# A change to a kernel

A Trainium2 kernel in raw Bass. Each change is traced through the code before it is run; then its result is given, and at the end why.

## The inputs

From the reference program:

~~~python
D_MODEL = 1024
BATCH = 1
SEQ = 1024
DEPTH = 1
N_MEM = 256
A_HEADS = 4
A_HEAD_DIM = 64
A_V_DIM = 2 * A_HEAD_DIM
B_GROUPS = ((128, 1), (512, 4), (2048, 16))
B_HEADS_PER_GROUP = 4
B_HEAD_DIM = 128
C_HEADS = 4
C_HEAD_DIM = 128
N_BRANCHES = 3
BRANCH_WIDTH = 512
D_FF = -(-8 * D_MODEL // (3 * 256)) * 256
Q_BLOCK = 128
EPS = 1e-6
ALIBI_MAX_BIAS = 8.0
A_QK_COLS = A_HEADS * 2 * A_HEAD_DIM
A_V_COLS = A_HEADS * A_V_DIM
B_COLS = len(B_GROUPS) * B_HEADS_PER_GROUP * B_HEAD_DIM
C_Q_COLS = C_HEADS * C_HEAD_DIM
IN_SIZES = (A_QK_COLS, A_QK_COLS, A_V_COLS, B_COLS, B_COLS, B_COLS, C_Q_COLS)
D_IN = sum(IN_SIZES)
DEPTH_2 = 2
MEM_LEN = 256
HEAD_DIM = 64
N_MIX_HEADS = D_MODEL // HEAD_DIM
N_MEM_HEADS = 4
N_TOK_HEADS = N_MIX_HEADS - N_MEM_HEADS
TOK_WIDTH = N_TOK_HEADS * HEAD_DIM
MEM_WIDTH = N_MEM_HEADS * HEAD_DIM
MIX_WIDTH = TOK_WIDTH + MEM_WIDTH
Q_LORA = 384
KV_LORA = 256
QK_NOPE = 64
QK_ROPE = 32
V_DIM = HEAD_DIM
QK_DIM = QK_NOPE + QK_ROPE
CONV_W = 4
def setup_inputs(seed=0):
    out = dict(first_inputs(seed))
    for name, value in second_inputs(seed + 1).items():
        if name != "x":
            out[name + "_2"] = value
    return out
def setup_inputs(seed=0):
    import zlib
    import numpy as np
    out = dict(_drawn_inputs(seed))
    spreads = {}
    factors = {'norm_mix': 3.367,
     'b_gate': 8.0,
     'a_q_norm': 5.952,
     'a_k_norm': 6.366,
     'a_lambda_k1': 8.0,
     'a_lambda_q2': 8.0,
     'a_subln': 6.578,
     'b_q_norm': 8.0,
     'b_k_norm': 8.0,
     'mem_norm': 8.0,
     'c_q_norm': 8.0,
     'c_k_norm': 8.0,
     'norm_ffn': 3.95,
     'mem_2': 3.108,
     'mla_q_norm_2': 8.0,
     'mla_w_uq_2': 2.713,
     'mla_kv_norm_2': 8.0,
     'lru_conv_b_2': 6.271,
     'lru_b_rgate_2': 64.0,
     'lru_b_igate_2': 64.0,
     'w_mem_kv_2': 2.995,
     'ln_g_2': 3.972,
     'ln_b_2': 3.506}
    for name, (base, spread) in spreads.items():
        noise = np.random.default_rng([zlib.crc32(name.encode()), seed]).standard_normal(out[name].shape)
        drawn = base * np.exp(spread * noise) if base else spread * noise
        out[name] = __import__('jax').numpy.asarray(drawn.astype(out[name].dtype))
    for name, factor in factors.items():
        out[name] = (out[name] * factor).astype(out[name].dtype)
    return out
~~~

## The kernel

This version passes the check below. Parts that the changes do not touch are left out, as marked.

~~~python
import math
from contextlib import ExitStack
import numpy as np
import concourse.bass as bass
from concourse import mybir
from concourse.alu_op_type import AluOpType as ALU
F = mybir.dt.float32
R = mybir.dt.float32r
I32 = mybir.dt.int32
ACT = mybir.ActivationFunctionType
AX = mybir.AxisListType
T = 1024
# ... lines 13 to 24 left out
POOL_ROWS = (("w_out_2", 0, 0), ("w_out_2", 512, 0), ("w_out_2", 1024, 0), ("w_out_2", 1536, 0), ("w_out_2", 1024, 512))
# ... lines 26 to 28 left out
def weight_plan():
    plan, extra = [], {}
    def add(*parts):
        plan.append(list(parts))
# ... lines 33 to 59 left out
    for c in range(4):
        if c % 2:
            extra[len(plan)] = c // 2
# ... lines 63 to 82 left out
    for c in range(4):
        if c >= 2:
            extra[len(plan)] = c - 2
        add(("w_out_2", c % 2 * 512, 4, [(c // 2 * 512, 512)]))
# ... lines 87 to 90 left out
    for c in range(4):
        if c >= 2:
            extra[len(plan)] = c - 2
        add(("w_out_2", 1024 + c % 2 * 512, 4, [(c // 2 * 512, 512)]))
    return plan, extra
# ... lines 96 to 113 left out
        self.full, self.read, self.before = (filled, use), (drained, use), (drained, use - 1)
# ... lines 115 to 140 left out
        self.e, self.seen, self.step, self.steps, self.last = e, {}, step, 0, (step, 0)
    def wait_ge(self, sem, value):
        if self.seen.get(sem.name, 0) < value:
            self.seen[sem.name] = value
            self.e.wait_ge(sem, value)
# ... lines 146 to 148 left out
    def sig(self, signal):
        self.last = signal
        return signal[0]
    def inner(self):
        self.steps += 1
        self.last = (self.step, self.steps)
        return self.step
def build(nc, d):
    plan, extra = weight_plan()
    sizes = [sum(part_size(p) for p in parts) for parts in plan]
# ... lines 159 to 162 left out
    with ctx:
# ... lines 164 to 168 left out
        def signal(name, by=1):
# ... lines 170 to 172 left out
        def emit(kind, r=None):
# ... lines 174 to 177 left out
            return nc.alloc_sbuf_tensor_at(name, [128] + list(shape), dtype, offset=BASE + off)
        ident = at("ident", [128], F, 0)
        cols = at("cols", [NCOL], F, 512)
        stats = at("stats", [448], F, 512 + 4 * NCOL)
        assert 512 + 4 * NCOL + 4 * 448 <= 7 * KB, NCOL
        RAW = 7 * KB
        SPL = RAW + 16 * KB
        H = SPL + 32 * KB
        REST = H + 64 * KB
        END = 229368 - BASE
        raw = [at(f"raw{i}", [2048], F, RAW + 8 * KB * i) for i in range(2)]
        whi = [at(f"whi{i}", [2048], R, SPL + 16 * KB * i) for i in range(2)]
        wlo = [at(f"wlo{i}", [2048], R, SPL + 16 * KB * i + 8 * KB) for i in range(2)]
        hhi = at("hhi", [8, T], R, H)
        hlo = at("hlo", [8, T], R, H + 32 * KB)
        def rest(name, shape, dtype, off):
            n = 4 * int(np.prod(shape))
            assert REST + off + n <= END, (name, REST + off + n - END)
            return at(name, shape, dtype, REST + off)
        every = [(ctx.enter_context(nc.psum_tensor(f"ps{i}", [128, 512], F)), semaphore(f"filled{i}"),
                  semaphore(f"drained{i}"), [0]) for i in range(8)]
        DB_ALL, DB_TWO = Banks(every, (0, 1, 2, 3, 4, 7)), Banks(every, (0, 1))
        DB = DB_ALL
        SB = Banks(every, (2, 3, 4))
        TB_TWO, TB_THREE = Banks(every, (5, 6)), Banks(every, (4, 5, 6))
        TB = TB_TWO
        DB_OB = Banks(every, (0, 1, 7))
        SB2 = Banks(every, (2, 3))
        OB2 = Banks(every, (4, 7))
        DB_FOUR = Banks(every, (0, 1, 4, 7))
        def col(name, i=0, n=None):
            o, m = COLS[name]
            return cols[:, o + i:o + i + (m if n is None else n)]
        def load(name, dst, src, *after):
            r = Rec()
            r.dst, r.src, r.after, r.landed = dst, src, flat(*after), signal("ld_" + name, 16)
            emit("load", r)
            return r.landed
        def store(name, dst, src, *after, scattered=False):
            r = Rec()
            r.scattered = scattered
            r.dst, r.src, r.after, r.landed = dst, src, flat(*after), signal("st_" + name, 16)
            emit("store", r)
            return r.landed
        ws = {"loaded": 0, "split": 0, "used": 0}
        raw_free, spl_free, spl_done = [[], []], [[], []], {}
        ring, n = {}, 0
        for i in range(len(plan)):
            if i not in extra:
                ring[i] = n % 2
                n += 1
        extra_bufs, extra_free = [None, None], [[], []]
        w_todo, w_eager = [], [False]
        def w_load():
            i = ws["loaded"]
            if i >= len(plan):
                return
            ws["loaded"] += 1
            r = Rec()
            r.buf, r.n, r.raw_free = i % 2, sizes[i], flat(raw_free[i % 2])
            r.src = d["W"][starts[i]:starts[i + 1]].rearrange("(p n) -> p n", p=128)
            r.landed = signal(f"raw{i % 2}", 16)
            emit("w_load", r)
        def bufs_of(i):
            return extra_bufs[extra[i]] if i in extra else (whi[ring[i]], wlo[ring[i]])
        def w_split():
            i = ws["split"]
            if i >= len(plan) or (i in extra and not extra_bufs[extra[i]]):
                return
            ws["split"] += 1
# ... lines 248 to 253 stand in the diff
            def part(o):
                r = Rec()
# ... lines 256 to 263 stand in the diff
                spl_done[i] = r.lo_done
                emit("w_split", r)
                if o + step >= n:
                    raw_free[b] = [r.lo_done]
                    w_load()
            for o in range(0, n, step):
                w_todo.append((i, lambda o=o: part(o)))
            if w_eager[0]:
                w_pump(i)
        def w_pump(chunk=-1):
            if w_todo and chunk < 0:
                w_todo.pop(0)[1]()
            while w_todo and w_todo[0][0] <= chunk:
                w_todo.pop(0)[1]()
        def open_extra(name, x, hi, lo, *free):
            extra_bufs[x] = (rest(f"xhi_{name}{x}", [2048], R, hi), rest(f"xlo_{name}{x}", [2048], R, lo))
            extra_free[x] = flat(*free)
            assert extra[ws["split"]] == x
            w_split()
            w_pump(ws["split"])
        class Chunk:
            def __init__(self):
                self.i = ws["used"]
                ws["used"] += 1
                if self.i == 0:
                    w_split()
                w_pump(self.i)
                self.split = spl_done[self.i]
                self.bufs = bufs_of(self.i)
            def part(self, j):
                o = sum(part_size(p) for p in plan[self.i][:j])
                p = plan[self.i][j]
                n = part_size(p)
                return tuple(w[:, o:o + n].rearrange("p (k c) -> p k c", k=p[2]) for w in self.bufs)
            def done(self, full):
                if self.i in ring:
                    spl_free[ring[self.i]] = [full]
                    w_split()
        pend = []
        def tick():
            for g in list(pend):
                if next(g, 0) == 0:
                    pend.remove(g)
        def views(pair, cut):
            return tuple((lambda k, w=w: w[:, k, cut]) for w in pair)
        hpair = (hhi, hlo)
        def sl(a, n):
            return slice(a, a + n)
        def split_half(src, scale, k, hf, *free):
            r = Rec()
            cut = sl(512 * hf, 512)
            r.src, r.hi, r.lo, r.scale = src[:, k, cut], hhi[:, k, cut], hlo[:, k, cut], scale
            r.free = flat(*free)
            r.hi_done, r.lo_done = signal("rows_hi"), signal("rows_lo")
            emit("rows_split", r)
            return r.lo_done
        def mm3(place, out, lhs, rhs, nk, split, *operands, last=True, blocks=None, start=True, stop=True):
            r = Rec()
            r.place, r.out, r.lhs, r.rhs, r.last = place, out, lhs, rhs, last
            r.blocks, r.start, r.stop = blocks or [(k, None) for k in range(nk)], start, stop
            r.split, r.operands = split, flat(*operands)
            emit("mm3", r)
            w_pump()
            return place.full
        st_n = [0]
        def stat(n):
            if st_n[0] + n > 384:
                st_n[0] = 0
            o = st_n[0]
            st_n[0] += n
# ... lines 334 to 354 left out
        def row_T(src, t, ready, dst=None, unmix=False):
# ... lines 356 to 361 left out
            for q0 in range(0, nk, 4):
# ... lines 363 to 365 left out
                r.hi, r.lo = hi_t[:, q0:q0 + nb, cut], lo_t[:, q0:q0 + nb, cut]
                r.hi_done = signal("turned_hi")
# ... lines 368 to 398 left out
        w_split()
# ... lines 400 to 502 left out
        class Att:
# ... lines 504 to 606 left out
            def steps(self, units, lag_t, fill=None, fill_n=0, lag_v=1):
                n = len(units)
                for i in range(n + lag_t + lag_v + 1):
# ... lines 610 to 620 left out
                    while turns:
                        for g in list(turns):
                            if next(g, 0) == 0:
# ... lines 624 to 633 left out
                    if fill is not None:
                        for _ in range(fill_n(i) if callable(fill_n) else fill_n):
                            next(fill, None)
# ... lines 637 to 797 left out
        def projV0(j):
# ... lines 799 to 814 left out
            for s in range(2):
                by_tok = by_token(bV0[s][:, 0:T])
                for hf in range(2):
# ... lines 818 to 822 left out
                    next(turning, None)
# ... lines 824 to 832 left out
        for n in range(3):
            next(later_c)
# ... lines 835 to 876 left out
        def a_fills():
            for part in (projA(1), projA(2), projV(2), projA(3)):
                yield from part
            for n in range(16):
                yield next(fillB)
# ... lines 882 to 898 left out
        def gates():
            for g in GATE_ORDER:
                first = g == GATE_ORDER[0]
                def split_out():
                    for c in range(4):
                        r = Rec()
                        r.src, r.hi, r.lo = orw[:, c, :], ohi[:, c, :], olo[:, c, :]
                        if g == 1:
                            r.src = r.src.rearrange("p (r i m) -> p r m i", r=4, i=2)
                            r.hi, r.lo = [x.rearrange("p (r m i) -> p r m i", r=4, i=2) for x in (r.hi, r.lo)]
                        r.free = flat(gm["load"][c // 2], b_read, gm["branch"])
                        r.hi_done, r.lo_done = signal("out_hi"), signal("out_lo")
                        emit("out_split", r)
                    osp[:] = [r.lo_done]
# ... lines 913 to 1044 left out
        def b_fills():
            for j in range(4):
                fill = near_fill(j)
                some = (3, 3, 3, 2, 2, 2, 2, 2, 2, 3) if j else (2,) * 8
                for n in some:
                    for _ in range(n):
                        next(fill, None)
# ... lines 1052 to 1058 left out
                for n in range(8):
                    for _ in range(2 if j == 1 and n > 3 else 1):
                        next(fill, None)
# ... lines 1062 to 1066 left out
            for n in range(12):
                if n == 7:
                    gm["load"].append(load("out0", orw[:, 2:4, :], d["outs"][0][:, 2:4, :], t_outA, b_units[63].s_full))
                if n in (4, 9):
                    next(gate_gen)
# ... lines 1072 to 1080 left out
        next(gate_gen)
# ... lines 1082 to 1166 left out
        def f_half(ch, strip, f_free, hf, made):
# ... lines 1168 to 1178 left out
            r.tanh, r.hi_done, r.lo_done = signal("f_tanh"), signal("f_hi"), signal("f_lo")
            r.hi, r.lo = fh[:, cut], fl[:, cut]
            emit("silu", r)
            scr.free[r.si] = [r.lo_done]
            made.append(r.lo_done)
# ... lines 1184 to 1338 left out
        def gate_half_strip(ch, s, w0, hf, *free):
            return next(gate_half(ch, s, w0, hf, (0, 8), *free))
# ... lines 1341 to 1466 left out
        def first_proj():
            for n in range(4):
                yield next(proj0)
            for place in kr_turns():
                kr_places.append(place)
                yield
                yield next(proj0)
# ... lines 1474 to 1509 left out
        def y_split(hf, ks, free_of):
            for k in ks:
                y_rows[k, hf] = split_half(gT, 0.5 / ALPHA, k, hf, free_of(k))
        m_steps = attM.steps(us, lag_t=2, fill=fills_m(), fill_n=1, lag_v=2)
        for i, _ in enumerate(m_steps):
            if i - len(us) in (0, 1, 2):
                y_split(0, [i - len(us)], lambda k: [pairs[k][-1].fin, us[-1].s_full, pairs[4][-1].v_full, q_turned[0]])
# ... lines 1517 to 1524 left out
        def out_ln(layer, res, t_res, made, free, after, home):
# ... lines 1526 to 1532 left out
            y_split(1, (0, 1, 2, 3), made)
            open_extra(f"ln{layer}", 1, 0, 8 * KB, read(0, 1, 2, 3))
            y_split(1, (6, 7, 4, 5), made)
# ... lines 1536 to 1567 left out
        y_split(0, (3, 4, 6, 7, 5), made_of)
# ... lines 1569 to 1600 left out
        attL = Att([x[:, :] for x in lE] + [col("q_norm", 0, 256)], [x[:, :] for x in lPT] + [col("lam"), col("q_norm", 256, 256)],
                   [x[:, :] for x in lO], SB2, DB_FOUR, together=True, paired=True)
        for s_ in (attL.E, attL.PT, attL.O):
            s_.free = [[c_dead, m_fin, free1, ln_tok[7]] for _ in s_.bufs]
        mem_us = mem_units(kv[0], qm_tok, t_kv1b)
        att_steps = attL.steps(mem_us, 2, lag_v=2)
        DB = DB_FOUR
        def dense_half(ch, part, hf):
            p = DB.take()
            m = mm3(p, p.ps[:, :], views(ch.part(part), slice(0, 128)), views(hpair, sl(hf * 512, 512)), 8, ch.split)
            return p, m
        def decay(L):
            L.a_done, L.t_done = signal("decay_a"), signal("decay_t")
            emit("decay_exp", L)
            L.root = signal("decay_root")
            emit("decay_root", L)
            yield
            emit("decay_in", L)
            yield
            L.out = signal("lru_out")
            emit("lru_scan", L)
            g_tok[L.s] = L.out
        y_made = lambda k: [mem_us[-1].fin if k > 5 else g_tok[k], h_free]
        left = iter(())
        t_pad = t_pad0
        lru_prev = free1
        for s in range(6):
            L = Rec()
            L.s, L.conv = s, []
            ch = Chunk()
            for hf in range(2):
                r = Rec()
                r.place, m = dense_half(ch, 0, hf)
                r.dst, r.free = up[:, 3 + hf * 512:515 + hf * 512], flat(t_pad, free1)
                evac(r.place, [(r.dst, r.place.ps[:, :])], r.free)
                drain(left)
                c = Rec()
                c.s, c.up_ready, c.conv = s, r.place.read, signal("conv")
                c.cut, c.at = sl(hf * 512, 512), hf * 512
                emit("conv", c)
                L.conv.append(c.conv)
                next(att_steps, None)
            t_pad = c.conv
            prev = flat(g_tok[s - 1] if s else free1)
            for hf in range(2):
                r = Rec()
                r.place, m = dense_half(ch, 1, hf)
                r.o, r.free, r.tanh = gg[:, hf * 512:hf * 512 + 512], prev, signal("g_tanh")
                emit("gate_strip", r)
                next(att_steps, None)
            ch.done(m)
            if s == 5:
                h_free = [m]
                y_split(0, (0, 1), y_made)
                w_pump(ws["split"])
            for gi, (dst, bias) in enumerate(((rg, ex), (ig, zq))):
                for hf in range(2):
                    r = Rec()
                    r.cut = slice(hf * 512, hf * 512 + 512)
                    r.place, r.w, r.conv, r.free = DB.take(), lw[:, s, gi, :], L.conv[hf], prev
                    r.dst, r.bias = dst[:, r.cut], bias[:, s:s + 1]
                    emit("lru_gate", r)
                    L.gates = r.place.read
                    m = r.place.full
                next(att_steps, None)
            next(att_steps, None)
            L.ig_done = signal("lru_in")
            emit("lru_in", L)
            left = decay(L)
            if s == 5:
# ... lines 1671 to 1679 stand in the diff
        t_rh1 = {t: load(f"h1b{t}", x1b[:, t, :], d["h1"][:, t, :], h1_st[7], l_dead) for t in range(8)}
        def out_row(t, done):
            store("out", d["out"][t * 128:(t + 1) * 128, :], x1b[:, t, :], done)
        out_ln(1, x1b, t_rh1, y_made, l_dead, out_row,
               [mem_us[-1].v_full, mem_us[-1].fin, mem_us[-1].s_full])
        while pend:
            tick()
        out_stores = [counted_to for counted_to in ((sems["st_" + k], counted["st_" + k]) for k in
                                                   ("out", "h1", "x2", "kv1", "outB"))] + t_outC + t_outA
        block = ctx.enter_context(nc.Block())
        @block.sync
        def _(e):
            w = Waits(e, None)
            for kind, r in work:
                if kind == "w_load":
                    w.wait_each(r.raw_free)
                    e.dma_start(raw[r.buf][:, 0:r.n], r.src).then_inc(r.landed[0], 16)
                elif kind == "load":
                    w.wait_each(r.after)
                    e.dma_start(r.dst, r.src).then_inc(r.landed[0], 16)
                elif kind == "store":
                    w.wait_each(r.after)
                    e.dma_start(r.dst, r.src, allow_slow_non_contiguous=r.scattered).then_inc(r.landed[0], 16)
            for stored in out_stores:
                w.wait_ge(*stored)
        @block.tensor
        def _(e):
            w = Waits(e, None)
            def mm3_run(r):
                (lh, ll), (rh, rl) = r.lhs, r.rhs
                n = 3 * len(r.blocks)
                m = 0
                for k, made in r.blocks:
                    if made:
                        w.wait_ge(*made)
                    for a, b in ((lh(k), rh(k)), (lh(k), rl(k)), (ll(k), rh(k))):
                        x = e.matmul(r.out, a, b, start=(r.start and m == 0), stop=(r.stop and m == n - 1))
                        m += 1
                return x
            def turn(place, blocks, rows=128):
                for j, b in enumerate(blocks):
                    x = e.transpose(place.ps[0:rows, j * 128:(j + 1) * 128], b, ident[:, :])
                return x
            for kind, r in work:
                if kind == "mm3":
                    w.wait_ge(*r.place.before)
                    w.wait_ge(*r.split)
                    w.wait_each(r.operands)
                    x = mm3_run(r)
                    if r.last:
                        x.then_inc(r.place.full[0], 1)
                elif kind == "row_T":
                    w.wait_ge(*r.place.before)
                    w.wait_ge(*t_ident)
                    w.wait_each(r.ready)
                    turn(r.place, [r.src[:, j * 128:(j + 1) * 128] for j in range(r.nb)]).then_inc(r.place.full[0], 1)
                elif kind == "v_turn":
                    w.wait_ge(*r.place.before)
                    w.wait_ge(*r.strip)
                    for x, (o, n) in enumerate(r.cuts):
                        y = e.transpose(r.place.ps[0:n, x * 128:(x + 1) * 128], r.buf[:, o:o + n], ident[:, :])
                    y.then_inc(r.place.full[0], 1)
                elif kind == "qk_turn":
                    w.wait_ge(*r.turned.before)
                    w.wait_ge(*r.scaled)
                    turn(r.turned, [r.nb[:, j * 128:(j + 1) * 128] for j in range(2)]).then_inc(r.turned.full[0], 1)
                elif kind == "scores":
                    for p in r.parts:
                        w.wait_ge(*p.place.before)
                        w.wait_each(p.u.qk_ready)
                    o = 0
                    for b in range(len(r.parts[0].blocks)):
                        n = r.parts[0].blocks[b][1].shape[-1]
                        for p in r.parts:
                            x = e.matmul(p.place.ps[:, o:o + n], *p.blocks[b], start=True, stop=True)
                            if b == len(p.blocks) - 1:
                                x.then_inc(p.place.full[0], 1)
                        o += n
                elif kind == "prob":
                    w.wait_ge(*r.place.before)
                    w.wait_each(r.ready)
                    for j, (o, n) in enumerate(r.u.cuts[r.q0:r.q0 + r.k]):
                        x = e.transpose(r.place.ps[0:n, j * 128:(j + 1) * 128], r.u.E[:, o:o + n], ident[:, :])
                    x.then_inc(r.place.full[0], 1)
                elif kind == "value":
                    w.wait_ge(*r.v_place.before)
                    w.wait_each(r.pt_read)
                    w.wait_each(r.v_ready)
                    for j in range(r.nblk):
                        x = e.matmul(r.v_place.ps[:, 0:r.ew], r.PT[:, j * 128:(j + 1) * 128], r.V[j],
                                     start=(j == 0), stop=(j == r.nblk - 1))
                    x.then_inc(r.v_place.full[0], 1)
                elif kind == "feature_value":
                    w.wait_ge(*r.v_place.before)
                    w.wait_each(r.pt_read)
                    w.wait_each(r.v_ready)
                    for j, (_, n) in enumerate(r.cuts):
                        x = e.matmul(r.v_place.ps[:, 0:128], r.V[j], r.PT[0:n, j * 128:(j + 1) * 128],
                                     start=(j == 0), stop=(j == r.nblk - 1))
                    x.then_inc(r.v_place.full[0], 1)
                elif kind == "pair_value":
                    w.wait_ge(*r.v_place.before)
                    w.wait_each(r.v_ready)
                    for j in range(r.nblk):
                        for s, u in enumerate((r.mate, r)):
                            x = e.matmul(r.v_place.ps[64 * s:64 * s + 64, 0:128], u.V[j], u.PT[:, j * 128:(j + 1) * 128],
                                         start=(j == 0), stop=(j == r.nblk - 1))
                    w.wait_ge(*r.spread)
                    e.transpose(r.v_place.ps[:, 128:256], r.o, ident[:, :]).then_inc(r.v_place.full[0], 1)
                elif kind == "fin_T":
                    w.wait_ge(*r.f_place.before)
                    w.wait_ge(*r.v_place.read)
                    turn(r.f_place, [r.o]).then_inc(r.f_place.full[0], 1)
                elif kind == "kr_turn":
                    w.wait_ge(*r.place.before)
                    w.wait_ge(*r.rotated)
                    turn(r.place, [kr96[:, r.q0 + j, :] for j in range(4)], 96).then_inc(r.place.full[0], 1)
                elif kind == "mq_turn":
                    w.wait_ge(*r.place.before)
                    w.wait_ge(*r.rotated)
                    turn(r.place, r.src, 96).then_inc(r.place.full[0], 1)
                elif kind == "lru_gate":
                    w.wait_ge(*r.place.before)
                    w.wait_ge(*r.conv)
                    w.wait_ge(*t_lw)
                    e.matmul(r.place.ps[:, :], r.w, xc[:, r.cut], start=True, stop=True).then_inc(r.place.full[0], 1)
        @block.scalar
# ... lines 1807 to 1813 stand in the diff
                    e.activation(r.hi, r.raw, ACT.Copy).then_inc(w.sig(r.hi_done), 1)
                elif kind == "row_sq":
                    w.wait_ge(*w.last)
                    w.wait_each(r.loaded)
                    e.activation(r.junk, r.src, ACT.Square, accum_out=r.ss).then_inc(w.sig(r.summed), 1)
                elif kind == "row_T":
                    w.wait_ge(*w.last)
                    w.wait_ge(*r.place.full)
                    pv = r.place.ps[:, 0:r.nb * 128].rearrange("p (k c) -> p k c", k=r.nb)
                    e.activation(r.hi, pv, ACT.Copy).then_inc(w.sig(r.hi_done), 1)
                elif kind == "small":
                    w.wait_ge(*w.last)
                    w.wait_ge(*lam_sum)
                    e.activation(lsum[:, 2:4], lsum[:, 0:2], ACT.Exp).then_inc(w.sig(lam_exp), 1)
                elif kind == "qk_square":
                    w.wait_ge(*w.last)
                    w.wait_ge(*r.place.read)
                    w.wait_each(r.sq_free)
                    e.activation(r.sq, r.nb, ACT.Square).then_inc(w.sig(r.squared), 1)
                elif kind == "qk_out":
                    w.wait_ge(*r.turned.full)
                    w.wait_ge(*t_small)
                    for x, (dst, gain, _) in enumerate(r.outs):
                        v = r.turned.ps[:, x * 128:(x + 1) * 128]
                        if len(dst.shape) == 3:
                            v = v.rearrange("p (m i) -> p m i", i=2)
                        w.wait_ge(*w.last)
                        w.wait_each(r.frees[x])
                        a = e.activation(dst, v, ACT.Copy, scale=gain)
                        a.then_inc(w.sig(r.turned.read) if x else w.inner(), 1)
                elif kind == "evac":
                    w.wait_ge(*r.place.full)
                    w.wait_each(r.free)
                    for x, (dst, src) in enumerate(r.dsts):
                        w.wait_ge(*w.last)
                        a = e.activation(dst, src, ACT.Copy)
                        a.then_inc(w.sig(r.place.read) if x == len(r.dsts) - 1 else w.inner(), 1)
                elif kind == "v_turn":
                    w.wait_ge(*w.last)
                    w.wait_ge(*r.place.full)
                    n, rows = 128 * len(r.cuts), r.cuts[0][1]
                    dst = r.buf[0:rows, r.at:r.at + n]
                    e.activation(dst, r.place.ps[0:rows, 0:n], ACT.Copy).then_inc(w.sig(r.place.read), 1)
                elif kind == "exp":
                    w.wait_ge(*w.last)
                    w.wait_ge(*r.scored)
                    e.activation(r.e, r.e, ACT.Exp, bias=r.nm, scale=-1.0, accum_out=r.den).then_inc(w.sig(r.done), 1)
                elif kind == "prob" and not r.by_dve:
                    w.wait_ge(*w.last)
                    w.wait_ge(*r.place.full)
                    w.wait_each(r.u.PT_free)
                    dst = r.u.PT[:, r.q0 * 128:(r.q0 + r.k) * 128]
                    e.activation(dst, r.place.ps[:, 0:r.k * 128], ACT.Copy).then_inc(w.sig(r.place.read), 1)
                elif kind == "o_square":
                    w.wait_ge(*w.last)
                    w.wait_ge(*r.v_place.full)
                    w.wait_each(r.O_free)
                    w.wait_ge(*r.mixed)
                    e.activation(r.o, r.v_place.ps[:, 0:128], ACT.Square, scale=r.r0, accum_out=r.ss).then_inc(w.sig(r.summed), 1)
                elif kind == "fin_T":
                    w.wait_ge(*w.last)
                    w.wait_ge(*r.f_place.full)
                    w.wait_each(r.oT_after)
                    if r.og is not None:
                        w.wait_ge(*t_small)
                        e.activation(r.oT, r.f_place.ps[:, 0:128], ACT.Copy, scale=r.og).then_inc(w.sig(r.f_place.read), 1)
                    else:
                        e.activation(r.oT, r.f_place.ps[:, 0:128], ACT.Copy).then_inc(w.sig(r.f_place.read), 1)
                elif kind == "out_split":
                    w.wait_ge(*w.last)
                    w.wait_each(r.free)
                    e.activation(r.hi, r.src, ACT.Copy).then_inc(w.sig(r.hi_done), 1)
# ... lines 1886 to 1899 left out
                elif kind == "rows_split":
                    w.wait_ge(*w.last)
                    w.wait_each(r.free)
                    e.activation(r.hi, r.src, ACT.Copy, scale=r.scale).then_inc(w.sig(r.hi_done), 1)
                elif kind == "silu":
# ... lines 1905 to 1911 left out
                    e.activation(r.hi, r.t[:, :], ACT.Copy, scale=0.5).then_inc(w.sig(r.hi_done), 1)
# ... lines 1913 to 1966 left out
        def _(e):
# ... lines 1968 to 1971 left out
            def lo_of(r, src):
                e.tensor_tensor(r.lo, src, r.hi.bitcast(F), ALU.subtract).then_inc(w.sig(r.lo_done), 1)
            def rotate(x1_, x2_, o1, o2, w1_, w2_, done):
# ... lines 1975 to 1978 left out
                e.tensor_tensor(o1, w1_[0], w1_[1], ALU.subtract).then_inc(w.inner(), 1)
                w.wait_ge(*w.last)
                e.tensor_tensor(o2, w2_[0], w2_[1], ALU.add).then_inc(w.sig(done) if done else w.inner(), 1)
            def angles():
# ... lines 1983 to 1992 left out
                for out, shift in ((rt[2][:, :, :], 0.0), (rt[3][:, :, :], 0.25)):
                    inner(lambda: e.tensor_scalar(k, a, 1.0 / (2.0 * math.pi), shift, ALU.mult, ALU.add))
                    inner(lambda: e.tensor_scalar(k, k, MAGIC, None, ALU.add))
                    inner(lambda: e.tensor_scalar(k, k, MAGIC, None, ALU.subtract))
# ... lines 1997 to 2029 left out
            for kind, r in work:
                if kind == "w_split" and not r.by_pool:
                    w.wait_ge(*w.last)
                    w.wait_ge(*r.hi_done)
                    lo_of(r, r.raw)
# ... lines 2035 to 2039 left out
                elif kind == "row_T":
                    w.wait_ge(*w.last)
                    w.wait_ge(*r.hi_done)
                    pv = r.place.ps[:, 0:r.nb * 128].rearrange("p (k c) -> p k c", k=r.nb)
                    e.tensor_tensor(r.lo, pv, r.hi.bitcast(F), ALU.subtract).then_inc(w.sig(r.place.read), 1)
                elif kind == "small":
# ... lines 2046 to 2053 left out
                    inner(lambda: e.tensor_tensor(nlam, lsum[:, 3:4], lsum[:, 2:3], ALU.subtract))
# ... lines 2055 to 2132 left out
                elif kind == "b_weights":
                    (nm, ns), (fm, fs), (wn, wf) = r.near, r.far, r.w
                    w.wait_each(r.ready)
                    inner(lambda: e.tensor_tensor(wf, nm, fm, ALU.subtract))
# ... lines 2137 to 2150 left out
                elif kind == "out_split":
                    w.wait_ge(*w.last)
                    w.wait_ge(*r.hi_done)
# ... lines 2154 to 2165 left out
                elif kind == "rows_split":
                    w.wait_ge(*w.last)
                    w.wait_ge(*r.hi_done)
                    x = e.scalar_tensor_tensor(r.lo, r.src, r.scale, r.hi.bitcast(F), ALU.mult, ALU.subtract)
                    x.then_inc(w.sig(r.lo_done), 1)
# ... lines 2171 to 2175 left out
                elif kind == "silu":
# ... lines 2177 to 2184 left out
                    w.wait_ge(*r.hi_done)
                    x = e.scalar_tensor_tensor(r.lo, t, 0.5, r.hi.bitcast(F), ALU.mult, ALU.subtract)
                    x.then_inc(w.sig(r.lo_done), 1)
                elif kind == "m2_split":
                    w.wait_ge(*w.last)
                    w.wait_ge(*m2_hi)
                    e.tensor_tensor(m2l[:, :, :], m2r[:, :, :], m2h[:, :, :].bitcast(F), ALU.subtract).then_inc(w.sig(m2_lo), 1)
# ... lines 2192 to 2200 left out
                    w.wait_ge(*r.read)
                    a, b = [mq[:, :, :].rearrange("p t (s c) -> p t s c", s=2)[:, :, :, o:o + 16] for o in (64, 80)]
                    for out, x_, cs_ in zip(rt2, (a, b, a, b), (cs, sn, sn, cs)):
                        w.wait_ge(*w.last)
                        e.tensor_tensor(out, x_, per_head(cs_), ALU.mult).then_inc(w.inner(), 1)
                elif kind == "q_rotated":
                    a, b = [mq[:, :, :].rearrange("p t (s c) -> p t s c", s=2)[:, :, :, o:o + 16] for o in (64, 80)]
                    w.wait_ge(*w.last)
                    e.tensor_tensor(a, rt2[0], rt2[1], ALU.subtract).then_inc(w.inner(), 1)
                    w.wait_ge(*w.last)
                    e.tensor_tensor(b, rt2[2], rt2[3], ALU.add).then_inc(w.sig(r.done), 1)
                elif kind == "gate_strip":
                    w.wait_ge(*w.last)
                    w.wait_ge(*r.tanh)
                    e.scalar_tensor_tensor(r.o, r.o, 1.0, r.place.ps[:, :], ALU.add, ALU.mult).then_inc(w.sig(r.place.read), 1)
                elif kind == "pair_mul":
                    w.wait_ge(*w.last)
                    w.wait_ge(*r.v_place.full)
                    w.wait_each(r.g_ready)
                    inner(lambda: e.tensor_tensor(r.gate, r.v_place.ps[:, 128:256], r.gate, ALU.mult))
                    w.wait_ge(*w.last)
                    e.tensor_tensor(r.gate, r.v_place.ps[:, 0:128], r.gate, ALU.mult).then_inc(w.sig(r.v_place.read), 1)
                elif kind == "ln_add":
                    w.wait_ge(*w.last)
                    w.wait_ge(*r.place.full)
                    w.wait_ge(*r.before)
                    x = e.tensor_tensor_reduce(out=r.o, in0=r.place.ps[:, :], in1=r.o, scale=ALPHA, scalar=0.0,
                                               op0=ALU.add, op1=ALU.add, accum_out=r.sum)
                    x.then_inc(w.sig(r.place.read), 1)
                elif kind == "ln_stats":
                    w.wait_ge(*w.last)
                    x = e.tensor_scalar(r.sum0, r.sum0, r.sum1, -1.0 / T, ALU.add, ALU.mult)
                    x.then_inc(w.sig(r.mean), 1)
                    w.wait_each(r.loaded)
                    w.wait_each(r.free)
                    inner(lambda: e.scalar_tensor_tensor(lcen[:, :], r.r, r.sum0, r.g, ALU.add, ALU.mult))
                elif kind == "ln_apply":
                    w.wait_ge(*r.rstd)
                    w.wait_ge(*w.last)
                    e.scalar_tensor_tensor(r.r, lcen[:, :], r.ss, r.b, ALU.mult, ALU.add).then_inc(w.sig(r.done), 1)
                elif kind == "lru_small":
                    lru_consts()
                elif kind == "lru_pad":
                    pad_up()
                elif kind == "conv":
                    s, o = r.s, xc[:, r.cut]
                    w.wait_ge(*w.last)
                    w.wait_ge(*r.up_ready)
                    e.tensor_scalar(o, up[:, r.at:r.at + 512], col("conv_w", 4 * s, 1), col("conv_b", s, 1),
                                    ALU.mult, ALU.add).then_inc(w.inner(), 1)
                    for k in range(1, 4):
                        w.wait_ge(*w.last)
                        x = e.scalar_tensor_tensor(o, up[:, r.at + k:r.at + k + 512], col("conv_w", 4 * s + k, 1), o, ALU.mult, ALU.add)
                        x.then_inc(w.sig(r.conv) if k == 3 else w.inner(), 1)
                elif kind == "lru_in":
                    w.wait_ge(*w.last)
                    w.wait_ge(*r.gates)
                    e.scalar_tensor_tensor(ig[:, :], ig[:, :], 1.0, xc[:, :], ALU.add, ALU.mult).then_inc(w.sig(r.ig_done), 1)
                elif kind == "decay_in":
                    w.wait_ge(*r.root)
                    inner(lambda: e.scalar_tensor_tensor(tv[:, :], av[:, :], 1.0, tv[:, :], ALU.add, ALU.mult))
                    inner(lambda: e.tensor_tensor(tv[:, :], tv[:, :], ig[:, :], ALU.mult))
                elif kind == "lru_scan":
                    inner(lambda: e.tensor_tensor_scan(hs[:, :], av[:, :], tv[:, :], 0.0, ALU.mult, ALU.add))
                    w.wait_ge(*w.last)
                    w.wait_ge(*y_free)
                    e.tensor_tensor(gT[:, r.s, :], gg[:, :], hs[:, :], ALU.mult).then_inc(w.sig(r.out), 1)
        @block.gpsimd
        def _(e):
            w = Waits(e, semaphore("pool_step"))
# ... lines 2271 to 2276 stand in the diff
                    w.wait_each(r.free)
                    e.tensor_copy(r.hi, r.raw).then_inc(w.inner(), 1)
                    w.wait_ge(*w.last)
                    e.tensor_tensor(r.lo, r.raw, r.hi.bitcast(F), ALU.subtract).then_inc(w.sig(r.lo_done), 1)
                elif kind in ("row_sq", "qk_sum", "o_square", "ln_stats"):
                    n = r.ss.shape[-1]
                    w.wait_ge(*w.last)
                    w.wait_ge(*r.summed)
                    e.tensor_scalar(r.ss, r.ss, 1.0 / r.ss_n, EPS, ALU.mult, ALU.add).then_inc(w.inner(), 1)
                    w.wait_ge(*w.last)
                    w.wait_ge(*t_hn)
                    e.tensor_tensor(r.ss, r.ss, half_neg[:, 0:n], ALU.pow).then_inc(w.sig(r.rstd), 1)
                elif kind == "kr":
                    w.wait_ge(*w.last)
                    w.wait_each(kr_free)
                    e.memset(kr96[:, :, 0:64], 0.0).then_inc(w.sig(kr_set), 1)
def tables():
    p = np.arange(128)[:, None]
    dist = np.concatenate([np.abs(4 * (np.arange(A_TAB)[None, :] - 129 - p) + c) for c in range(4)], axis=1).astype(np.float32)
    tab_a = -dist
    sb = (2.0 ** (-8.0 * np.arange(1, 13) / 12)).reshape(3, 4)
    tab_b = []
    for j in range(4):
        row = []
        for i, g in ((0, 0), (0, 1), (0, 2), (1, 1), (1, 2)):
            c = np.arange(B_TAB[g])[None, :]
            if g == 0:
                dd = c - 64 - p
                ok = np.abs(dd) <= 64
            elif g == 1:
                sub = 2 * (c % 128 - p) + c // 128 - i
                dd, ok = 4 * sub, np.abs(sub) <= 64
            else:
                dd, ok = 8 * (c - p), (c - p) % 2 == 0
            row.append(np.where(ok, -sb[g, j] * np.abs(dd) * math.sqrt(128.0), NEG))
        tab_b.append(np.concatenate(row, axis=1))
    tab_b = np.stack(tab_b).astype(np.float32)
    tab_m = np.where(np.arange(512)[None, :] - 384 <= p, 0.0, NEG).astype(np.float32)
    return tab_a, tab_b, tab_m
def kernel(**inputs):
    import concourse.bacc as bacc
    from concourse.bass_utils import run_bass_kernel_spmd
    a = {k: np.asarray(v) for k, v in inputs.items()}
    mats = {
        "w_mem_kv": a["w_mem_kv"][0], "w_in": a["w_in"][0], "w_gate": a["w_gate"][0],
        "w_branch": a["w_branch"][0].reshape(1536, 1024), "w_out": a["w_out"][0], "w_ffn_gate": a["w_ffn_gate"][0],
        "w_ffn_up": a["w_ffn_up"][0], "w_ffn_down": a["w_ffn_down"][0], "w_mem_kv_2": a["w_mem_kv_2"].reshape(2048, 512),
        "mla_w_in_2": a["mla_w_in_2"][0], "mla_w_uq_2": a["mla_w_uq_2"][0], "mla_w_ukv_2": a["mla_w_ukv_2"][0],
        "w_out_2": a["w_out_2"].reshape(2048, 1024), "lru_w_in_2": a["lru_w_in_2"][0],
    }
    stream = []
    for parts in weight_plan()[0]:
        row = []
        for name, r0, nk, cut in parts:
            w = np.concatenate([mats[name][r0:r0 + nk * 128, c:c + n] for c, n in cut], axis=1)
            row.append(w.reshape(nk, 128, -1).transpose(1, 0, 2).reshape(128, -1))
        stream.append(np.concatenate(row, axis=1).reshape(-1))
    rows = lambda v: np.broadcast_to(v.reshape(1, -1), (128, v.size))
    feat = lambda v: v.reshape(-1, 128).T
    vec = {
        "a_q_norm": np.tile(a["a_q_norm"].reshape(64, 1), (2, 1)), "a_k_norm": np.tile(a["a_k_norm"].reshape(64, 1), (2, 1)),
        "a_subln": a["a_subln"].reshape(128, 1), "b_q_norm": a["b_q_norm"].reshape(128, 1),
        "b_k_norm": a["b_k_norm"].reshape(128, 1), "c_q_norm": a["c_q_norm"].reshape(128, 1),
        "c_k_norm": a["c_k_norm"].reshape(128, 1), "b_gate": feat(a["b_gate"]),
        "lam": rows(np.concatenate([a["a_lambda_q1"], a["a_lambda_k1"], a["a_lambda_q2"], a["a_lambda_k2"]], axis=1)),
        "q_norm": rows(a["mla_q_norm_2"]), "kv_norm": rows(a["mla_kv_norm_2"]),
        "conv_w": a["lru_conv_w_2"][0].reshape(4, 6, 128).transpose(2, 1, 0).reshape(128, 24),
        "conv_b": feat(a["lru_conv_b_2"]), "b_r": feat(a["lru_b_rgate_2"]), "b_i": feat(a["lru_b_igate_2"]),
        "lru_lam": feat(a["lru_lambda_2"]),
        "inv_freq": rows((np.float32(10000.0) ** (-np.arange(16, dtype=np.float32) / np.float32(16))).astype(np.float32)),
# ... lines 2347 to 2372 left out
~~~

## The check

Each version is built for the chip and then run in the instruction-level simulator with its race detector on. The run must end, and the outputs must be finite and agree with the reference within bounds. A version can fail by a data race, a semaphore race, a deadlock, NaN or inf, wrong values, a read of memory that it has not written, or a refusal by the build. The simulator fills memory that was never written with NaN and refuses most reads of bytes that still belong to an earlier tile.

## Change 1, to the kernel above

~~~diff
--- before.py
+++ after.py
@@ -248,6 +248,7 @@
             b, n = i % 2, sizes[i]
             free = flat(extra_free[extra[i]]) if i in extra else flat(spl_free[ring[i]])
             h, l = bufs_of(i)
+            lo_pool = plan[i][0][0] == "w_out_2"
             by_pool = i >= POOL_FROM and plan[i][0][0] in POOL_SPLITS or \
                 (*plan[i][0][:2], plan[i][0][3][0][0]) in POOL_ROWS
             step = -(-n // (POOL_PARTS if by_pool else SPLIT_PARTS) // 32) * 32
@@ -256,8 +257,8 @@
                 cut = slice(o, min(o + step, n))
                 r.raw, r.hi, r.lo, r.free = raw[b][:, cut], h[:, cut], l[:, cut], free
                 r.loaded = (semaphore(f"raw{b}"), 16 * (i // 2 + 1))
-                r.by_pool = by_pool
-                if by_pool:
+                r.by_pool, r.lo_pool = by_pool, by_pool and lo_pool
+                if by_pool and not lo_pool:
                     r.lo_done = signal("w_pool")
                 else:
                     r.hi_done, r.lo_done = signal("w_hi"), signal("w_lo")
@@ -1671,9 +1672,10 @@
                 y_split(0, (2, 3), y_made)
             next(left)
         drain(att_steps)
-        y_split(0, (4, 6, 7), y_made)
+        next(left)
+        y_split(0, [4], y_made)
         drain(left)
-        y_split(0, [5], y_made)
+        y_split(0, (6, 7, 5), y_made)
         m_fin = [mem_us[-1].fin, g_tok[5]]
         l_dead = flat(mem_us[-1].v_full, m_fin, mem_us[-1].s_full)
         DB = DB_ALL
@@ -1807,7 +1809,7 @@
         def _(e):
             w = Waits(e, semaphore("act_step"))
             for kind, r in work:
-                if kind == "w_split" and not r.by_pool:
+                if kind == "w_split" and (r.lo_pool or not r.by_pool):
                     w.wait_ge(*w.last)
                     w.wait_ge(*r.loaded)
                     w.wait_each(r.free)
@@ -2271,6 +2273,10 @@
             for kind, r in work:
                 if kind == "half_neg":
                     e.memset(half_neg, -0.5).then_inc(w.sig(t_hn), 1)
+                elif kind == "w_split" and r.lo_pool:
+                    w.wait_ge(*w.last)
+                    w.wait_ge(*r.hi_done)
+                    e.tensor_tensor(r.lo, r.raw, r.hi.bitcast(F), ALU.subtract).then_inc(w.sig(r.lo_done), 1)
                 elif kind == "w_split" and r.by_pool:
                     w.wait_ge(*w.last)
                     w.wait_ge(*r.loaded)
~~~

### Trace

1. The diff in order.
- Hunk 1 adds a flag `lo_pool`, true when chunk `i` starts with `w_out_2`.
- Hunk 2 sets `r.lo_pool = by_pool and lo_pool`. A chunk with both flags no longer signals `w_pool`; it takes `w_hi` and `w_lo`. Touched: `raw[b]`, the hi and lo split buffers, `spl_done`, `raw_free`.
- Hunk 3 advances `left` once before `y_split(0, [4])`, drains it, then splits 6, 7, 5. Touched: `hhi`, `hlo`, `gT`, `tv`, `av`, `rows_hi`, `rows_lo`.
- Hunk 4 lets ScalarE make hi for `lo_pool` chunks.
- Hunk 5 adds a GpSimd branch that makes lo alone.

2. Which chunks change engine? The two `w_out_2` loops give (row, column) pairs (0,0), (512,0), (0,512), (512,512) and then (1024,0), (1536,0), (1024,512), (1536,512). `POOL_ROWS` names (0,0), (512,0), (1024,0), (1536,0) and (1024,512). `POOL_SPLITS` and `POOL_FROM` are left out. If `POOL_SPLITS` does not name `w_out_2`, which the explicit row list suggests, then (0,512), (512,512) and (1536,512) stay on the ScalarE and VectorE path with `r.by_pool` false and `r.lo_pool` false.

3. Is each part handled exactly once per engine? For a `lo_pool` part, ScalarE enters through `r.lo_pool or not r.by_pool`. VectorE tests `not r.by_pool` and skips. GpSimd meets the `r.lo_pool` branch before the `r.by_pool` branch. One hi and one lo result. For a plain by-pool part, `r.lo_pool` is False, so ScalarE skips and GpSimd does both; its `w_pool` signal matches. For a VectorE part, `r.lo_pool` is `False and ...`, a defined value. No increment is missing or doubled.

4. Are the new operands legal? GpSimd subtracts `r.hi.bitcast(F)` from `r.raw` into `r.lo`, all SBUF, the same instruction that the older branch issues. ScalarE runs the same Copy as on other chunks. The 32-multiple slices are unchanged. No PSUM operand reaches GpSimd.

5. Does GpSimd need `r.free` and `r.loaded`? The new branch waits only on `r.hi_done`. ScalarE waits `r.loaded` and `r.free` before the activation that raises `w_hi`, so both facts come along with it. `w_hi` has ScalarE as its only incrementer, in queue order with `w.wait_ge(*w.last)` between instructions. That side closes.

6. Who increments `w_lo`? VectorE does through `lo_of(r, ...)`: `.then_inc(w.sig(r.lo_done), 1)`. GpSimd now does too, with the same `r.lo_done` from `signal("w_lo")`. The tokens are cumulative counts in emission order, so a token of value v means "the v-th increment emitted has happened" only if increments arrive in that order. Previously each of `w_lo` and `w_pool` had one engine behind it, and each engine waited for its own last signal. Now the order must hold between two queues.

7. Take the border (1024,512) then (1536,512). Let the earlier chunk's parts carry `w_lo` values v+1 to v+p, made by GpSimd, and the first part of (1536,512) carry v+p+1, made by VectorE. Before its subtract VectorE waits on `*w.last`, its own previous signal, and `r.hi_done`, a ScalarE count. Does either imply that GpSimd finished v+p? ScalarE after producing hi of part v+p waits only for its own last signal, `r.loaded` and `r.free`; none of these is the GpSimd result.

8. Could `r.loaded` or raw reuse supply the order? `raw` alternates by `i % 2`. The load of chunk i waits on `raw_free` of chunk i-2, that is its last lo. Chunk i-1 sits in the other raw buffer, so its last lo is not covered. Here i-1 is exactly the GpSimd chunk.

9. Could `r.free` supply it? (1536,512) is extra 1, opened by `open_extra(f"ln{layer}", 1, 0, 8 * KB, read(0, 1, 2, 3))`. The body of `read` is left out. The name and its arguments point to reads of `gT` rows 0 to 3. Nothing printed ties them to the lo half of (1024,512), though unseen lines might.

10. The first layer has the same border the other way along: (512,0) on GpSimd, then (0,512), extra 0, on VectorE. Ring chunks also border an unlike predecessor: (0,0) and (1024,0) follow other matrices. If that predecessor is split by VectorE, GpSimd's first subtract of the new chunk waits for `w_hi` alone, while VectorE may still be behind in its queue with the predecessor's last lo. `spl_free[ring[i]]` names the matmul of the earlier chunk on the same ring slot, two ring chunks back, which does not cover i-1. Several borders thus each need an edge that the printed code does not give.

11. What does a swap do? Suppose VectorE's part lands while GpSimd's last part is still running. The count reaches v+p through the wrong increment. `mm3` waits `w.wait_ge(*r.split)` with value v+p and would read the chunk's lo buffer before its last slice is written. `w_load` waits on `raw_free[b] = [r.lo_done]` and could overwrite raw under GpSimd. The `w.last` self-waits can likewise be met by the other engine's increment. Different increments can meet one wait, which is a fault of the semaphore before it is one of the data.

12. Could it deadlock instead? Every engine walks `work` in one order, and each wait names tokens emitted earlier. A VectorE self-wait on v+p+1 merely stalls until GpSimd delivers v+p, whose hi was emitted earlier too. No cycle.

13. Hunk 3: `decay` yields twice. The loop's `next(left)` at s = 5 emits `decay_exp` and `decay_root`; the new `next(left)` emits `decay_in`. Then row 4 needs `g_tok[4]`, set when the previous generator was drained in trip s = 5. `drain(left)` emits `lru_scan` and sets `g_tok[5]`; rows 6 and 7 need `mem_us[-1].fin`, after `drain(att_steps)`; row 5 comes last. `rows_hi` and `rows_lo` keep one engine each. VectorE's `decay_in` waits on `root`, emitted before it. This hunk closes.

14. Weighing: operand rules, coverage and the reordered tail hold. The merged `w_lo` has two incrementing engines with cumulative waits and no printed order at the chunk borders. The expected first failure is a semaphore race on `w_lo`; stale lo data would be its consequence. The doubt left is whether the unseen `read` and queue traffic order every border by chance.

Verdict before the run: it fails with a semaphore race (chance of passing: 14 in 100).

### Result

The version failed with a semaphore race.

~~~text
SemaphoreRace: DVE (I-34145) increments semaphore 137:s_w_lo from 166 to 167 and is not ordered after Pool (I-36735)'s wait for it >= 163, which can be met by Pool (I-36733) (incremented it to 163) and also by this update: on hardware the wait may pass after either.
~~~

## Trying a fix

Steps 6, 7 and 11 found it: Pool's increment to 163 and its wait for at least 163 are met by DVE's unordered 166 to 167 on `w_lo`. Repair must leave one incrementing engine per count; `w_pool` already belongs to GpSimd, so no engine has to stall.

~~~diff
--- before.py
+++ after.py
@@ -259,8 +259,7 @@
                 r.loaded = (semaphore(f"raw{b}"), 16 * (i // 2 + 1))
                 r.by_pool, r.lo_pool = by_pool, by_pool and lo_pool
-                if by_pool and not lo_pool:
-                    r.lo_done = signal("w_pool")
-                else:
-                    r.hi_done, r.lo_done = signal("w_hi"), signal("w_lo")
+                if lo_pool or not by_pool:
+                    r.hi_done = signal("w_hi")
+                r.lo_done = signal("w_pool" if by_pool else "w_lo")
                 spl_done[i] = r.lo_done
                 emit("w_split", r)
~~~

Every GpSimd lo half now counts on `w_pool`, and `w_lo` is left to VectorE; each engine waits for its own last signal, so both counts rise in emission order. `mm3`, `w_load` and the self-waits carry the token itself and follow the new name. `w_hi` keeps ScalarE alone. No semaphore or buffer is added. The remaining risk is a second fault in the reordered tail or in left-out lines; the printed waits show none. Chance of passing: 91 in 100.

The patched version passed the check.

The patched version passed the check and was not run on a chip. The patch cures the fault: `lo_pool` chunks keep ScalarE's hi and GpSimd's lo, and nothing of the change is given up. The words "are met by" before the patch are wrong: by the message only Pool's wait is concerned, and DVE's update can meet it. Nor "must" a repair leave one incrementing engine per count: waits that order the increments of the two engines would also do. The reordered tail passed with the rest.

## Why change 1 failed

The rule is that an increment able to meet a wait without being counted by it must be ordered after that wait, or after the increments that the wait counted; the message names the first of these two orders. Before the change, `w_lo` had VectorE alone and `w_pool` GpSimd alone, each chained by `w.last`. Hunk 2 made GpSimd increment `w_lo` too, with no order between the reported DVE update and Pool's wait.

The engines run independently on a chip. The reported wait passing early is probably mild by itself, but `mm3` and `w_load` use the same counts, so harm there is possible by the code; not run.

The trace in hindsight. The forecast of a semaphore race was right. Step 6 found the two incrementing engines, step 7 the missing order, and step 11 the self-wait, the likely kind of wait in the message.

Step 10 is false in "the same border the other way along": (512,0) on GpSimd, then (0,512) on VectorE, runs in the same direction as step 7. Step 5's "waits only on `r.hi_done`" and step 10's "waits for `w_hi` alone" are false too: the new branch first executes `w.wait_ge(*w.last)`, the self-wait of step 11.

Step 2 guessed at `POOL_SPLITS`, and step 9 left `read` open. The failing run settles that at least one DVE update lacks an order after a Pool wait; it does not name the chunks. Step 13's reordered tail remains in the patched version, whose pass supports that it closes.

To carry over. When part of a producer's work moves to another engine, check that its cumulative semaphore still has one incrementing engine, or that each increment that a wait does not count is ordered after that wait or after the increments that it counts, self-waits included.
